# A change to a kernel

A Trainium2 kernel in Tile for eight cores. Each change is traced through the code before it is run; then its result is given, and at the end why.

## The inputs

From the reference program:

~~~python
D_MODEL = 1024
BATCH = 1
SEQ = 1024
DEPTH = 2
CHUNK = 64
HEAD_DIM = 64
A_Q_HEADS = 8
A_KV_HEADS = 2
A_WINDOW = 128
A_WINDOW_CHUNKS = A_WINDOW // CHUNK
B_HEADS = 8
SB_BLOCK = 128
C_HEADS = 16
C_LEFT_CHUNKS = 8
C_REL_CLIP = 256
C_REL_SIZE = (CHUNK - 1) + C_REL_CLIP + 1
T5_BUCKETS = 32
T5_MAX_DIST = 128
N_GROUPS = 4
EXPERTS_PER_GROUP = 8
N_EXPERTS = N_GROUPS * EXPERTS_PER_GROUP
D_EXPERT = 512
MOE_TOP_K = 2
MOE_BLOCK = 128
DEEPNORM_ALPHA = (2 * DEPTH) ** 0.25
DEEPNORM_BETA = (8 * DEPTH) ** -0.25
LN_EPS = 1e-5
NEG_INF = -1e30
N_EVEN = (DEPTH + 1) // 2
N_ODD = DEPTH // 2
A_Q_W = A_Q_HEADS * HEAD_DIM
A_KV_W = A_KV_HEADS * HEAD_DIM
B_W = B_HEADS * HEAD_DIM
AB_SPLIT_SIZES = (A_Q_W, A_KV_W, A_KV_W, B_W, B_W, B_W)
AB_IN = sum(AB_SPLIT_SIZES)
AB_OUT = A_Q_W + B_W
C_W = C_HEADS * HEAD_DIM
kernel_name = "hybrid_swa_stickbreak_chunkattn_hmoe"
_drawn_inputs = setup_float32
def setup_float32(seed: int = 0) -> dict:
    key = jax.random.key(0)
    ks = jax.random.split(key, 18)
    f32 = jnp.float32
    nrm = lambda k, shape, sc: jax.random.normal(k, shape, f32) * sc
    return {
        "x": nrm(ks[0], (BATCH, SEQ, D_MODEL), 1.0),
        "ab_w_in": nrm(ks[1], (N_EVEN, D_MODEL, AB_IN), D_MODEL ** -0.5),
        "ab_w_out": nrm(ks[2], (N_EVEN, AB_OUT, D_MODEL), AB_OUT ** -0.5 * DEEPNORM_BETA),
        "ab_sinks": nrm(ks[3], (N_EVEN, A_Q_HEADS), 0.5),
        "t5_bias": nrm(ks[4], (T5_BUCKETS, A_Q_HEADS), 0.5),
        "c_w_in": nrm(ks[5], (N_ODD, D_MODEL, 3 * C_W), D_MODEL ** -0.5),
        "c_w_out": nrm(ks[6], (N_ODD, C_W, D_MODEL), C_W ** -0.5 * DEEPNORM_BETA),
        "c_rel_bias": nrm(ks[7], (N_ODD, C_HEADS, C_REL_SIZE), 0.5),
        "ln_gain": 1.0 + nrm(ks[8], (DEPTH, 2, D_MODEL), 0.02),
        "ln_bias": nrm(ks[9], (DEPTH, 2, D_MODEL), 0.02),
        "moe_w_group": nrm(ks[10], (DEPTH, D_MODEL, N_GROUPS), D_MODEL ** -0.5),
        "moe_b_group": nrm(ks[11], (DEPTH, N_GROUPS), 0.01),
        "moe_w_router": nrm(ks[12], (DEPTH, N_GROUPS, D_MODEL, EXPERTS_PER_GROUP), D_MODEL ** -0.5),
        "moe_b_router": nrm(ks[13], (DEPTH, N_GROUPS, EXPERTS_PER_GROUP), 0.01),
        "moe_w_gate": nrm(ks[14], (DEPTH, N_EXPERTS, D_MODEL, D_EXPERT), D_MODEL ** -0.5),
        "moe_w_up": nrm(ks[15], (DEPTH, N_EXPERTS, D_MODEL, D_EXPERT), D_MODEL ** -0.5),
        "moe_w_down": nrm(ks[16], (DEPTH, N_EXPERTS, D_EXPERT, D_MODEL), D_EXPERT ** -0.5 * DEEPNORM_BETA),
    }
def setup_float32(seed=0):
    import zlib
    import numpy as np
    out = dict(_drawn_inputs(seed))
    spreads = {}
    factors = {'ab_sinks': 25.416,
     'c_rel_bias': 2.957,
     'moe_b_group': 17.033,
     'moe_b_router': 7.258,
     't5_bias': 2.956}
    for name, (base, spread) in spreads.items():
        noise = np.random.default_rng([zlib.crc32(name.encode()), seed]).standard_normal(out[name].shape)
        drawn = base * np.exp(spread * noise) if base else spread * noise
        out[name] = jnp.asarray(drawn.astype(out[name].dtype))
    for name, factor in factors.items():
        out[name] = (out[name] * factor).astype(out[name].dtype)
    return out
def setup_inputs():
    return {k: jnp.asarray(v).astype(jnp.bfloat16) for k, v in setup_float32(0).items()}
~~~

## The kernel

This version passes the check below. Parts that the changes do not touch are left out, as marked.

~~~python
import numpy as np
import ml_dtypes
import concourse.bass as bass
import concourse.tile as tile
from concourse import mybir
from concourse.libnrt import (
    TRN2_NUM_CORES_PER_NODE as NODE,
    PhysicalAddress,
    get_dma_mask_from_physical,
    logical_to_physical_core_id,
)
from concourse.kernels.custom_comms.mesh import (
    tile_mesh_alltoall_device,
    tile_mesh_einops_device,
)
ACT = mybir.ActivationFunctionType
ALU = mybir.AluOpType
AX = mybir.AxisListType
BF = mybir.dt.bfloat16
F32 = mybir.dt.float32
F16 = mybir.dt.float16
U32 = mybir.dt.uint32
RG = [list(range(8))]
NEG = -1e30
ALPHA = float((2 * 2) ** 0.25)
EPS = 1e-5
IA = 1.0 / ALPHA
C = 24
NE = 4
M = NE * C
def input_shard_spec():
    return {}
def _t5_bucket(rel):
    nb, max_exact = 16, 8
    ret = np.where(rel > 0, nb, 0)
    n = np.abs(rel)
    nf = np.maximum(n, 1).astype(np.float32)
    large = max_exact + (
        np.log(nf / np.float32(max_exact)) / np.float32(np.log(128 / max_exact)) * np.float32(nb - max_exact)
    ).astype(np.int32)
    large = np.minimum(large, nb - 1)
    return ret + np.where(n < max_exact, n, large)
def _constants():
    p = np.arange(128)
    ident = np.eye(128)
    tri = -(p[:, None] >= p[None, :]).astype(np.float32)
    nones = -np.ones((128, 128))
    upper = (p[:, None] < p[None, :]).astype(np.float32)
    anti = (p[:, None] + p[None, :] == 127).astype(np.float32)
    onehot = np.zeros((128, 384))
    r = np.arange(383)
    onehot[_t5_bucket(r - 255), r] = 1.0
    return np.concatenate([ident, tri, nones, upper, anti, onehot], axis=1).astype(ml_dtypes.bfloat16)
def kernel(tc, ins, outs):
# ... lines 55 to 58 left out
    def enter(guard):
        obj = guard.__enter__()
        ctx.append(guard)
        return obj
# ... lines 63 to 68 left out
    def open_wide(name):
        wide[0] = tc.psum_pool(name=name, bufs=1)
        return wide[0].__enter__()
    def close_wide():
        wide[0].__exit__(None, None, None)
    psum = [open_wide("wide0")]
    def pbank(shape, dtype=F32, name="pbank"):
        return psum1.tile(shape, dtype, name=name, tag="b1", bufs=2)
    def pbig(shape, dtype=F32, name="pbig"):
        return psum[0].tile(shape, dtype, name=name, tag="big", bufs=3)
    def after(inst, *others):
        for o in others:
            tc.add_manual_dep(
                inst.ins,
                o.ins.name,
                mybir.DependencyInfo(mybir.DependencyClass.Sync, mybir.DependencyReason.DATA),
                reason="bulk loads behind the small ones",
            )
    def act_set(name, pin=True):
        ins_ = nc.scalar.preload_act_table_set(name)
        if pin:
            tc.keep_in_program_order(ins_)
        return ins_
    def warm(n, scratch=None):
        if scratch is None:
            scratch = pbank([128, 512], name="warm")[:]
        for _ in range(n):
            nc.tensor.matmul(scratch, lhsT=zero[:, 0:128], rhs=zero[:, 0 : scratch.shape[1]], start=True, stop=True, skip_group_check=True)
    zero = const.tile([128, 512], BF, name="zero")
# ... lines 98 to 100 left out
    fence = []
    def evac(dst, src, scale=None):
        flip[0] ^= 1
        if flip[0]:
            if scale is None:
                nc.vector.tensor_copy(dst, src)
            else:
                nc.vector.tensor_scalar_mul(dst, src, scale)
        elif scale is None:
            nc.scalar.copy(dst, src)
        else:
            nc.scalar.mul(dst, src, scale)
    cst = const.tile([128, 1024], BF, name="cst")
    table = nc.inline_tensor(_constants(), name="cst_table")
    def load_constants(lo, hi):
        nc.sync.dma_start(out=cst[:, lo:hi], in_=table[:, lo:hi])
    load_constants(0, 128)
    ident, tri, nones, upper, anti = (cst[:, i * 128 : (i + 1) * 128] for i in range(5))
    oh5 = cst[0:32, 640 : 640 + 383]
    dram = enter(tc.tile_pool(name="dram", bufs=1, space=bass.MemoryType.DRAM))
    ph0 = tc.sbuf_pool(name="ph0", bufs=1)
    p0 = ph0.__enter__()
    wo = p0.tile([128, 8, 1024], BF, name="wo")
    qkA = p0.tile([64, 8, 2, 128], BF, name="qkA")
    qkB = p0.tile([128, 8, 2, 128], BF, name="qkB")
    v = p0.tile([128, 8, 128], BF, name="v")
    yT = p0.tile([128, 1024], BF, name="yT")
# ... lines 128 to 130 left out
    xT = p0.tile([128, 8, 128], BF, name="xT")
    sendA = p0.tile([64, 8, 2, 128], BF, name="sendA")
    sendB = p0.tile([128, 8, 2, 128], BF, name="sendB")
    sendV = p0.tile([128, 8, 128], BF, name="sendV")
    w_ab = ins["ab_w_in"][0].rearrange("(t p) n -> p t n", p=128)
    t5c = const.tile([32, 1], BF, name="t5c")
    nc.scalar.dma_start(out=t5c[:], in_=ins["t5_bias"][:, bass.ds(pid, 1)])
    sink = const.tile([128, 1], BF, name="sink")
    nc.scalar.dma_start(out=sink[:], in_=ins["ab_sinks"][0:1, bass.ds(pid, 1)].partition_broadcast(128))
    xown = const.tile([128, 1024], BF, name="xown")
    nc.sync.dma_start(out=xown[:], in_=x_in[0, bass.ds(pid * 128, 128), :])
    def load_wab(name, lo, n):
        t = p0.tile([128, 8, n], BF, name=name)
        nc.sync.dma_start(out=t[:], in_=w_ab[:, :, lo : lo + n])
        return t
# ... lines 146 to 150 left out
    w_qa = p0.tile([128, 8, 512], BF, name="w_qa")
    rel = const.tile([128, 2, 3], BF, name="rel")
# ... lines 153 to 160 left out
    def before(block):
        nc.gpsimd.affine_select(
            out=block, in_=block, pattern=[[1, 128]], compare_op=ALU.is_gt, fill=0.0, base=0, channel_multiplier=-1
        )
    t5b = const.tile([32, 128], BF, name="t5b")
    nc.gpsimd.tensor_copy(t5b[:], t5c[:].to_broadcast([32, 128]))
    sinkf = const.tile([128, 1], F32, name="sinkf")
    nc.gpsimd.tensor_copy(sinkf[:], sink[:])
    wr = const.tile([128, 2, 8, 40], BF, name="wr")
    rb = const.tile([1, 2, 40], BF, name="rb")
    ones1 = const.tile([1, 128], BF, name="ones1")
# ... lines 172 to 183 left out
        dmas.append(nc.sync.dma_start(out=rb[:, l, 0:4], in_=ins["moe_b_group"][l : l + 1, :]))
# ... lines 185 to 190 left out
    nhalf = const.tile([128, 1], F32, name="nhalf")
    nc.vector.memset(nhalf[:], -0.5)
    iota = const.tile([128, 8 * M], F16, name="iota")
# ... lines 194 to 196 left out
    def load_ln(l, *behind, names=("ln_gain", "ln_bias")):
        for nm in names:
            lnt[nm] = keep.tile([128, 2, 1024], BF, name=nm)
            dma = nc.sync.dma_start(
                out=lnt[nm][:].rearrange("p k n -> p (k n)"),
                in_=ins[nm][l : l + 1].rearrange("o k n -> o (k n)").partition_broadcast(128),
            )
            after(dma, *behind)
    last_load = []
    def expert_weights(nm, l, e):
        return ins[nm][l, bass.ds(e, 1)].rearrange("o (t p) f -> p (o t) f", p=128)
    def load_weights(l, experts, *behind, parts=3):
        tiles = []
        last_load.clear()
        for e in experts:
            g = pools[e // 2].tile([128, 8, 512], BF, name="wg", tag="wg")
            u = pools[e // 2].tile([128, 8, 512], BF, name="wu", tag="wu")
            d = pools[e // 2].tile([128, 4, 1024], BF, name="wd", tag="wd")
            tiles.append((g, u, d))
            load_parts(l, e, tiles[-1], (0, 1, 2)[:parts], *behind)
        return tiles
    def load_parts(l, e, tiles, which, *behind):
        for k in which:
            nm = ("moe_w_gate", "moe_w_up", "moe_w_down")[k]
            dma = nc.sync.dma_start(out=tiles[k][:], in_=expert_weights(nm, l, e * 8 + pid))
            after(dma, *behind)
            last_load.append(dma)
    def load_wc(j, *behind):
        tag = ("wg", "wu", "wd")[j % 3]
        t = wpool.tile([128, 4, 1024] if tag == "wd" else [128, 8, 512], BF, name=tag, tag=tag)
        view = t[:].rearrange("p a b -> p (a b)").rearrange("p (t n) -> p t n", n=512)
        col = (1024, 1536, 0, 512, 2048, 2560)[j]
        dma = nc.sync.dma_start(out=view, in_=w_c[:, :, col : col + 512])
        after(dma, *behind)
        last_load.append(dma)
        wc1.append(view)
    def toeplitz(name, vec, width, n):
        buf = dram.tile([128, width], BF, name=name + "_d")
        nc.sync.dma_start(out=buf[:], in_=vec)
        res = const.tile([128, n], BF, name=name)
        b = buf[:]
        src = bass.AP(b.tensor, b.offset + 127, [[width - 1, 128], [1, n]])
        fence.append(nc.sync.dma_start(out=res[:], in_=src))
        return res
    qdone = [None]
    def transposed_heads(w, cols, dst, which, scale=None, ps=None):
        if ps is None:
            ps = pbank([128, 4, 128], name="heads")
# ... lines 245 to 277 left out
    def project_vb():
        ps = pbank([128, 8, 64], name="vb")
        for d in range(8):
            nc.tensor.matmul(
                ps[:].rearrange("p s n -> p (s n)"), lhsT=xT[:, d, :], rhs=w_vb[:, d, :], start=d == 0, stop=d == 7
            )
        nc.vector.tensor_copy(sendV[:, :, 64:128], ps[:])
    def bias_a():
        pv = pbig([128, 1024], name="pv")[:, 0:383]
        nc.tensor.matmul(pv, lhsT=t5b[:], rhs=oh5, start=True, stop=True)
        vec5 = p0.tile([128, 383], BF, name="vec5")
        nc.vector.tensor_copy(vec5[:], pv)
        biasA = toeplitz("biasA", vec5[:], 383, 256)
        return biasA
# ... lines 292 to 295 left out
    relb = keep.tile([128, 2, 3, 128], BF, name="relb")
    def bias_vectors():
        after(nc.gpsimd.tensor_copy(relb[:], rel[:].unsqueeze(3).to_broadcast([128, 2, 3, 128])), weighed[0])
    def bias_c():
        for h in range(2):
            vecc = keep.tile([128, 767], BF, name=f"vecc{h}")
# ... lines 302 to 312 left out
    with tc.manual_schedule(engines={mybir.EngineType.PE, mybir.EngineType.DVE, mybir.EngineType.Activation}):
        warm(7)
        pt = pbank([128, 8, 128], BF, name="pt")
# ... lines 316 to 318 left out
        warm(8, pbig([128, 1024], name="warm")[:, 0:512])
        transposed_heads(w_kb, 512, sendB[64:128], 1)
        warm(6, pbig([128, 1024], name="warm")[:, 0:512])
# ... lines 322 to 329 left out
        after(nc.sync.dma_start(out=w_qa[:], in_=w_ab[:, :, 0:512]), *sent)
# ... lines 331 to 333 left out
        warm(5, pbig([128, 1024], name="warm")[:, 0:512])
# ... lines 335 to 337 left out
    def load_wo(k, *behind):
        dma = nc.sync.dma_start(
            out=wo[64 * k : 64 * k + 64, :, :],
            in_=ins["ab_w_out"][0, 512 * k : 512 * k + 512, :].rearrange("(r p) n -> p r n", p=64),
        )
        after(dma, *behind)
    def load_rest(*behind):
        load_wo(1, *behind)
        load_router(0, *behind)
        weights.extend(load_weights(0, (0,), *behind, parts=2))
# ... lines 348 to 350 left out
    def slot_of(kb):
        return 1 + (kb + 1) % 2 if weighing and kb > 2 else kb % 3
    weighing = []
    def scores_b(kb, between=()):
        W = 1024 - 128 * kb
# ... lines 356 to 376 left out
    def b_softplus(kb, between=()):
        W = 1024 - 128 * kb
        scores_b(kb, between)
        z = zs[slot_of(kb)]
        s = p0.tile([128, W], BF, name=f"sp{kb}")
# ... lines 382 to 384 left out
        if kb < 7:
            tail = p0.tile([128, W - 128], BF, name=f"tail{kb}")
# ... lines 387 to 390 left out
    def b_weights(kb):
        W = 1024 - 128 * kb
# ... lines 393 to 411 left out
        w = p0.tile([128, W], BF, name=f"wB{kb}")
# ... lines 413 to 429 left out
    mx = p0.tile([128, 8], F32, name="mx")
    nmx = p0.tile([128, 8], F32, name="nmx")
    sums = p0.tile([128, 8], F32, name="sums")
    esk = p0.tile([128, 8], F32, name="esk")
    pA = p0.tile([128, 8, 256], BF, name="pA")
    def a_scores(ps, i, j):
        lo = 0 if i else 128
        nc.tensor.matmul(
            ps[:, j, lo:256],
            lhsT=qkA[:, i, 0, :],
            rhs=qkA[:, i - 1 + lo // 128 : i + 1, 1, :],
            start=j == 0,
            stop=j == 1,
            skip_group_check=True,
        )
    def a_bias(ps, i2):
        sA = p0.tile([128, 2, 256], F32, name="sA", tag="sA", bufs=3)
# ... lines 447 to 471 left out
    def a_transpose(i4):
        pt = pbank([128, 4, 2, 128], BF, name="ptA")
        for j in range(4):
            i = 4 * i4 + j
            for k in range(2):
                nc.tensor.transpose(pt[:, j, k, :], pA[:, i, k * 128 : (k + 1) * 128], ident)
        ptS = p0.tile([128, 4, 2, 128], BF, name="ptS", tag="ptS", bufs=2)
        nc.vector.tensor_copy(ptS[:], pt[:])
        return ptS
    def a_values(i4, ptS):
        po = pbank([128, 512], name="poA")
        for j in range(4):
            i = 4 * i4 + j
            dst = po[0:64, j * 128 : (j + 1) * 128]
            if i > 0:
                nc.tensor.matmul(dst, lhsT=v[:, i - 1, 0:64], rhs=ptS[:, j, 0, :], start=True, stop=False)
            nc.tensor.matmul(dst, lhsT=v[:, i, 0:64], rhs=ptS[:, j, 1, :], start=i == 0, stop=True)
        nc.vector.tensor_scalar_mul(yT[0:64, i4 * 512 : (i4 + 1) * 512], po[0:64, :], IA)
    def a_pair(i2):
        ps = pbank([128, 2, 256], name="psA")
        return ps, [lambda z, j=j: a_scores(ps, 2 * i2 + j, j) for j in range(2)]
    with tc.manual_schedule(engines={mybir.EngineType.PE, mybir.EngineType.Activation}):
# ... lines 494 to 515 left out
        def a_begin(i2):
            ps, parts = a_pair(i2)
            for f in parts:
                f(None)
            if i2 == 0:
                for rows, cols in ((slice(0, 64), slice(0, 64)), (slice(0, 64), slice(192, 256)), (slice(64, 128), slice(0, 128))):
                    after(nc.vector.memset(biasA[rows, cols], NEG), *softplus0)
            sA.append(a_bias(ps, i2))
# ... lines 524 to 558 left out
    def a2a_and_project(y, wo_tile, resid):
        yR = keep.tile([128, 8, 128], BF, name="yR")
        tile_mesh_alltoall_device(
            tc, yR[:], y[:].rearrange("p (s f) -> p s f", s=8), replica_groups=RG
        )
        mix = []
        with tc.manual_schedule(engines={mybir.EngineType.PE}):
            scratch = pbig([128, 1024], name="warm")[:, 0:512]
            for _ in range(6):
                sending[0] = nc.tensor.matmul(
                    scratch, lhsT=zero[:, 0:128], rhs=y[:, 512:1024], start=True, stop=True, skip_group_check=True
                )
            if biasC:
                warm(6, scratch)
            else:
                bias_c()
            for h in range(2):
                m = pbank([128, 512], name="mix")
                cols = slice(h * 512, (h + 1) * 512)
                nc.tensor.matmul(m[:], lhsT=ident, rhs=resid[:, cols], start=True, stop=False)
                for r in range(8):
                    mm = nc.tensor.matmul(m[:], lhsT=yR[:, r, :], rhs=wo_tile[:, r, cols], start=False, stop=r == 7)
                    projected[0] = mm
                mix.append(m)
            warm(13, pbig([128, 1024], name="warm")[:, 0:512])
        return mix
    def layer_norm(mix, li):
        gain, shift = lnt["ln_gain"][:, li % 2, :], lnt["ln_bias"][:, li % 2, :]
        stats = keep.tile([128, 2, 6], F32, name="ln_st")
        for h in range(2):
            nc.vector.bn_stats(stats[:, h, :], mix[h][:])
        mv = keep.tile([128, 2], F32, name="ln_mv")
        nc.vector.bn_aggr(mv[:], stats[:])
        rstd = keep.tile([128, 1], F32, name="ln_rs")
        nc.vector.tensor_scalar_add(rstd[:], mv[:, 1:2], EPS / (ALPHA * ALPHA))
        nc.gpsimd.tensor_tensor(rstd[:], rstd[:], nhalf[:], op=ALU.pow)
        tmp = keep.tile([128, 1024], F32, name="ln_t")
        yb = keep.tile([128, 1024], BF, name="ln_b", bufs=2)
        with tc.manual_schedule(engines={mybir.EngineType.DVE}):
# ... lines 598 to 603 left out
    def transpose_tokens(pool, yb, name):
        yt = pool.tile([128, 8, 128], BF, name=name)
        for h in range(2):
            pt = pbank([128, 4, 128], BF, name="ptT")
            for d in range(4):
                o = (4 * h + d) * 128
                nc.tensor.transpose(pt[:, d, :], yb[:, o : o + 128], ident)
            if h == 0:
                nc.scalar.copy(yt[:, 0:4, :], pt[:])
            else:
                nc.vector.tensor_copy(yt[:, 4:8, :], pt[:])
        return yt
    slot0 = const.tile([128, 32], F32, name="slot0")
# ... lines 617 to 620 left out
    def overflow(pool, l, xb, xt, wt, idx, wts2, V2, cnt):
        I32 = mybir.dt.int32
        g, u, dn = wt
        cmax = pool.tile([1, 1], F32, name="cmax")
        nc.vector.reduce_max(out=cmax[:], in_=cnt[0:1].rearrange("p s e -> p (s e)"), axis=AX.X)
        cmi = pool.tile([1, 1], I32, name="cmi")
        nc.vector.tensor_copy(cmi[:], cmax[:])
        top = nc.values_load(cmi[0:1, 0:1], min_val=0, max_val=128, skip_runtime_bounds_check_because="a count of 128 tokens")
        with tc.If(top > C, preferred_fallthrough_block=False):
            over = pool.tile([128, 32], F32, name="over")
            nc.vector.tensor_sub(over[:], V2[:], slot0[:])
            nc.vector.tensor_scalar(over[:], over[:], float(C), None, op0=ALU.is_ge)
            wov = pool.tile([128, 34], F32, name="wov")
            junk2 = pool.tile([128, 32], F32, name="junk2")
# ... lines 635 to 643 left out
            extra = pool.tile([128, 1024], F32, name="extra")
            nc.vector.tensor_copy(extra[:], xb[:])
            hO = pool.tile([128, 4, 128], BF, name="hO")
            sgO = pool.tile([128, 128], BF, name="sgO")
            left = pool.tile([1, 34], I32, name="left")
            nc.vector.memset(left[:], 0)
            nc.vector.tensor_copy(left[0:1, 0:32].rearrange("p (e s) -> p s e", e=NE), cnt[0:1])
            with tc.For_i(0, 32, 1) as ex:
# ... lines 652 to 654 left out
                with tc.If(held > C, preferred_fallthrough_block=False):
                    for dst, nm in ((g, "moe_w_gate"), (u, "moe_w_up"), (dn, "moe_w_down")):
                        nc.sync.dma_start(out=dst[:], in_=expert_weights(nm, l, ex))
                    for m in range(4):
                        pgo = pbank([128, 2, 128], name="pgo")
                        for k, wk in enumerate((g, u)):
                            for d in range(8):
# ... lines 662 to 670 left out
                    for h in range(2):
                        c = slice(h * 512, (h + 1) * 512)
                        poo = pbank([128, 512], name="poo")
                        for m in range(4):
                            nc.tensor.matmul(poo[:], lhsT=hO[:, m, :], rhs=dn[:, m, c], start=m == 0, stop=m == 3)
                        nc.vector.scalar_tensor_tensor(
                            extra[:, c], poo[:], wov[:, 0:1], extra[:, c], op0=ALU.mult, op1=ALU.add
                        )
                wsh = pool.tile([128, 33], F32, name="wsh")
                nc.vector.tensor_copy(wsh[:], wov[:, 1:34])
                nc.vector.tensor_copy(wov[:, 0:33], wsh[:])
                lsh = pool.tile([1, 33], I32, name="lsh")
# ... lines 683 to 685 left out
    def moe(pool, l, xb, wts):
        half = 4 * M
        xs = [pool.tile([128, 8, half], BF, name=f"xs{k}") for k in range(2)]
        xr = [pool.tile([128, 8, half], BF, name=f"xr{k}") for k in range(2)]
        cnt = pool.tile([16, 8, NE], BF, name="cnt")
        cnr = pool.tile([16, 8, NE], BF, name="cnr")
        P = pool.tile([128, 8 * M], BF, name="P")
        P2 = pool.tile([128, 8 * M], BF, name="P2")
        Ps = pool.tile([128, 8 * M], BF, name="Ps")
        g8 = pool.tile([128, 8], F32, name="g8")
        pen = pool.tile([128, 4], F32, name="pen")
        em = pool.tile([128, 4, 8], F32, name="em")
        t8 = pool.tile([128, 8], F32, name="t8")
        ti = pool.tile([128, 8], U32, name="ti")
        E = pool.tile([128, 32], BF, name="E")
        idx = pool.tile([128, 2], F32, name="idx")
        V = pool.tile([128, 32], F32, name="V")
        V2 = pool.tile([128, 32], F32, name="V2")
        slot = pool.tile([128, 2], F32, name="slot")
        junk = pool.tile([128, 2, 32], F32, name="junk")
        ngm = pool.tile([128, 2], F32, name="ngm")
        gs = pool.tile([128, 1], F32, name="gs")
        ge = pool.tile([128, 4], F32, name="ge")
        e1 = pool.tile([128, 1], F32, name="e1")
        wts2 = pool.tile([128, 2], F32, name="wts2")
        den = pool.tile([128, 1], F32, name="den")
        V_ = nc.vector
        def move_shapes(e):
            nc.tensor.move_shape(
                [nc.tensor.shape_register(2 * e), nc.tensor.shape_register(2 * e + 1)],
                [[(1, n_e[e]), (C, 8)], [(1, n_e[e]), (half, 8)]],
            )
        with tc.manual_schedule(
            engines={mybir.EngineType.PE, mybir.EngineType.DVE, mybir.EngineType.Activation}
        ):
            xt = transpose_tokens(pool, xb, "x1T")
            pl = pbank([128, 40])
            nc.tensor.matmul(pl[:], lhsT=ones1[:], rhs=rb[:, l, :], start=True, stop=False)
            for d in range(8):
                nc.tensor.matmul(pl[:], lhsT=xt[:, d, :], rhs=wr[:, l, d, :], start=False, stop=d == 7)
            scratch = pbig([128, 1024], name="warm")[:, 0:512]
            warm(5, scratch)
            V_.max(g8[:], pl[:, 0:8])
            V_.tensor_scalar(pen[:], pl[:, 0:4], g8[:, 0:1], NEG, op0=ALU.is_lt, op1=ALU.mult)
            V_.tensor_add(
                em[:], pl[:, 8:40].rearrange("p (g e) -> p g e", g=4), pen[:].unsqueeze(2).to_broadcast([128, 4, 8])
            )
            emf = em[:].rearrange("p g e -> p (g e)")
            V_.max(t8[:], emf)
            V_.tensor_scalar(E[:], emf, t8[:, 1:2], None, op0=ALU.is_ge)
            pp = pbank([128, 64])
            nc.tensor.matmul(pp[:, 0:32], lhsT=upper, rhs=E[:], start=True, stop=True, skip_group_check=True)
            nc.tensor.matmul(pp[:, 32:64], lhsT=nones, rhs=E[:], start=True, stop=True, skip_group_check=True)
            warm(8, scratch)
            V_.max_index(ti[:], t8[:], emf)
            V_.tensor_copy(idx[:], ti[:, 0:2])
            V_.tensor_scalar(V[:], pp[:, 0:32], float(C), 8192.0, op0=ALU.is_ge, op1=ALU.mult)
            V_.scalar_tensor_tensor(V2[:], pp[:, 0:32], 0.0, slot0[:], op0=ALU.add, op1=ALU.add)
            V_.tensor_scalar_mul(ngm[:, 0:1], g8[:, 0:1], -1.0)
            V_.tensor_add(V[:], V[:], V2[:])
            V_.tensor_scalar_mul(ngm[:, 1:2], t8[:, 0:1], -1.0)
            for k in range(2):
                V_.scalar_tensor_tensor(
                    junk[:, k], iota[:, 0:32], idx[:, k : k + 1], V[:], op0=ALU.is_equal, op1=ALU.mult,
                    accum_out=slot[:, k : k + 1],
                )
            nc.scalar.mul(cnt[:], pp[0:16, 32:64].rearrange("p (e s) -> p s e", s=8), -1.0)
            nc.scalar.activation(ge[:], pl[:, 0:4], ACT.Exp, bias=ngm[:, 0:1], scale=1.0, accum_out=gs[:])
            nc.scalar.activation(e1[:], t8[:, 1:2], ACT.Exp, bias=ngm[:, 1:2], scale=1.0)
            act_set("silu_and_others", False)
            tile_mesh_alltoall_device(tc, cnr[:], cnt[:], replica_groups=RG, stream="counts")
            V_.tensor_scalar(P[:], iota[:], slot[:, 0:1], None, op0=ALU.is_equal)
            V_.tensor_scalar(P2[:], iota[:], slot[:, 1:2], None, op0=ALU.is_equal)
            V_.tensor_add(Ps[:], P[:], P2[:])
            most = pool.tile([1, NE], F32, name="most")
            rows_i = pool.tile([1, NE], mybir.dt.int32, name="rows_i")
            for d in range(8):
                pg = pbig([128, 1024], name="pg")
                for a, n in ((0, 512), (512, 8 * M - 512)):
                    hot = (P, P2) if d == 0 else (Ps,)
                    for one in hot:
                        nc.tensor.matmul(
# ... lines 768 to 772 left out
                        )
                dst = xs[d // 4][:, :, d % 4 * M : (d % 4 + 1) * M]
                src = pg[:, 0 : 8 * M].rearrange("p (s m) -> p s m", s=8)
                if d == 7:
                    packed = nc.scalar.copy(dst[:, 0:5], src[:, 0:5])
                    V_.tensor_copy(dst[:, 5:8], src[:, 5:8])
                elif d % 2 == 0:
                    nc.scalar.copy(dst, src)
                else:
                    V_.tensor_copy(dst, src)
                if d == 6:
                    nc.vector.reduce_max(out=most[:], in_=cnr[0:1].rearrange("p s e -> p e s"), axis=AX.X)
                    nc.vector.tensor_scalar(rows_i[:], most[:], float(C), 1.0, op0=ALU.min, op1=ALU.max)
# ... lines 786 to 793 left out
            n_e = []
            for e in range(NE):
                n_e.append(
                    nc.values_load(
                        rows_i[0:1, e : e + 1], engines=[mybir.EngineType.PE], min_val=1, max_val=C,
                        skip_runtime_bounds_check_because="clamped to 1..C just above",
                    )
                )
            move_shapes(0)
            xr4 = [x[:].rearrange("p s (d e c) -> p d e s c", d=4, e=NE) for x in xr]
            V_.tensor_scalar(den[:], e1[:], 1.0, gs[:], op0=ALU.add, op1=ALU.mult)
            V_.reciprocal(den[:], den[:])
            V_.tensor_scalar_mul(wts2[:, 0:1], den[:], IA)
            V_.tensor_mul(wts2[:, 1:2], wts2[:, 0:1], e1[:])
            Pw = Ps
            gathered = V_.tensor_scalar(Pw[:], P[:], wts2[:, 0:1], None, op0=ALU.mult)
            load_parts(l, 2, wts[2], (0, 1, 2)[1 - l :], gathered)
            load_parts(l, 3, wts[3], (0, 1), gathered)
            V_.tensor_scalar(P2[:], P2[:], wts2[:, 1:2], None, op0=ALU.mult)
            Po = pool.tile([128, 8 * M], BF, name="Po")
            parts = []
            for lo, n in ((0, 16), (16, 8)):
                part = Po[:, 32 * lo : 32 * (lo + n)]
                parts.append(part)
                a, b = (x[:].rearrange("p (s e c) -> p s e c", s=8, e=NE)[:, :, :, lo : lo + n] for x in (Pw, P2))
                V_.tensor_add(part.rearrange("p (e s c) -> p s e c", s=8, e=NE), a, b)
            PT = pool.tile([128, 2, NE, 128], BF, name="PT")
            pt = pbank([128, 2, NE, 128], BF, name="ptP")
            for k, rows in ((0, 128), (1, 64)):
                for e in range(NE):
                    nc.tensor.transpose(pt[0:rows, k, e, :], parts[k][:, e * rows : (e + 1) * rows], ident)
            nc.scalar.copy(PT[:, 0], pt[:, 0])
            nc.scalar.copy(PT[0:64, 1], pt[0:64, 1])
        rec = [pool.tile([128, NE, 1024], BF, name="rec0"), pool.tile([64, NE, 1024], BF, name="rec1")]
        hTs = {}
        acc3 = []
        def gate_up(e, m2):
            g, u, dn = wts[e]
            if m2 == 0:
                hTs[e] = pool.tile([128, 4, 8 * C], BF, name="hT", tag="hT", bufs=2)
            hT = hTs[e]
            pgu = acc3[m2][:].rearrange("p (k n) -> p k n", k=2)
            pgt, put = (pgu[:, k, 0 : 16 * C].rearrange("p (m s c) -> p m s c", m=2, s=8) for k in range(2))
            for ps, wt in ((pgt, g), (put, u)):
                for mm in range(2):
                    m = 2 * m2 + mm
                    for d in range(8):
                        gate = nc.tensor.matmul(
                            ps[:, mm].shape_from_register(nc.tensor.shape_register(2 * e)),
                            lhsT=wt[:, d, m * 128 : (m + 1) * 128],
                            rhs=xr4[d // 4][:, d % 4, e].shape_from_register(nc.tensor.shape_register(2 * e + 1)),
                            start=d == 0,
                            stop=d == 7,
                        )
            if e == 0 and m2 == 0:
                load_parts(l, 3, wts[3], (2,), gate)
                if l == 0:
                    for j in range(4):
                        load_wc(j, last_load[-1])
            sg = pool.tile([128, 2, 8, C], BF, name="sg", tag="sg", bufs=2)
            nc.scalar.activation(sg[:], pgt, ACT.Silu)
            for lo, n in ((0, 16), (16, 8)):
                for mm in range(2):
                    nc.vector.tensor_mul(
                        hT[:, 2 * m2 + mm, 8 * lo : 8 * (lo + n)].rearrange("p (s k) -> p s k", s=8),
                        sg[:, mm, :, lo : lo + n],
                        put[:, mm, :, lo : lo + n],
                    )
        def send(e, k, ob):
            tile_mesh_einops_device(
                tc,
                rec[k][:, e, :],
                ob[:],
                rearrange="R (S k) d -> S (R k) d",
                sizes={"S": 8},
                replica_groups=RG,
                stream=f"back{e % 2}{k}",
            )
        def down(e):
            dn, hT = wts[e][2], hTs[e]
            po = acc3[2]
            for h in range(2):
                for m in range(4):
                    nc.tensor.matmul(
                        po[:, h * 512 : (h + 1) * 512],
                        lhsT=hT[:, m, 0:128],
                        rhs=dn[:, m, h * 512 : (h + 1) * 512],
                        start=m == 0,
                        stop=m == 3,
                    )
            ob = pool.tile([128, 1024], BF, name="ob", tag="ob", bufs=2)
            nc.vector.tensor_copy(ob[:, 0:512], po[:, 0:512])
            nc.scalar.copy(ob[:, 512:1024], po[:, 512:1024])
            send(e, 0, ob)
            po2 = pbank([128, 512], name="po2")
            for m in range(4):
                for h in range(2):
                    nc.tensor.matmul(
                        po2[64 * h : 64 * h + 64, :],
                        lhsT=hT[:, m, 128:192],
                        rhs=dn[:, m, h * 512 : (h + 1) * 512],
                        start=m == 0,
                        stop=m == 3,
                        skip_group_check=True,
                    )
            ob2 = pool.tile([64, 1024], BF, name="ob2", tag="ob2", bufs=2)
            nc.vector.tensor_copy(ob2[:, 0:512], po2[0:64, :])
            nc.scalar.copy(ob2[:, 512:1024], po2[64:128, :])
            send(e, 1, ob2)
        with tc.manual_schedule(engines={mybir.EngineType.PE}):
            for k in range(3):
                acc3.append(pbig([128, 1024], name=f"acc{k}"))
                for h in range(2):
                    nc.tensor.matmul(acc3[k][:, 512 * h : 512 * h + 512], lhsT=zero[:, 0:128], rhs=zero[:], start=True, stop=True)
            warm(5, acc3[2][:, 0:512])
            for e in range(NE):
# ... lines 910 to 912 left out
                if e:
                    down(e - 1)
                gate_up(e, 1)
            mix = [acc3[0][:, 0:512], acc3[0][:, 512:1024]]
            halves = [slice(0, 512), slice(512, 1024)]
            def combine(e, h):
                for k, rows in ((0, 128), (1, 64)):
                    last = nc.tensor.matmul(
                        mix[h],
                        lhsT=PT[0:rows, k, e, :],
                        rhs=rec[k][:, e, halves[h]],
                        start=e == 0 and k == 0,
                        stop=False,
                        skip_group_check=True,
                    )
                return last
            for e in range(2):
                for h in range(2):
                    combine(e, h)
            down(NE - 1)
            for h in range(2):
                combined[0] = combine(2, h)
            warm(8, acc3[1][:, 0:512])
        overflow(pool, l, xb, xt, wts[3], idx, wts2, V2, cnt)
        with tc.manual_schedule(engines={mybir.EngineType.PE}):
            for h in range(2):
                nc.tensor.matmul(
                    mix[h], lhsT=ident, rhs=xb[:, halves[h]], start=False, stop=False, skip_group_check=True
                )
            for h in range(2):
                combine(3, h)
            if l == 0:
                warm(12, acc3[1][:, 0:512])
        return mix
    acc = a2a_and_project(yT, wo, xown)
    ph0b.__exit__(None, None, None)
# ... lines 949 to 952 left out
    weights.extend(load_weights(0, (1,), sending[0]))
    weights.extend(load_weights(0, (2,), projected[0], parts=1))
    weights.extend(load_weights(0, (3,), parts=0))
    x1b = layer_norm(acc, 0)
    with tc.sbuf_pool(name="moe0", bufs=1) as mp:
# ... lines 958 to 962 left out
    with tc.sbuf_pool(name="ph1", bufs=1) as p1:
        x2T = transpose_tokens(p1, x2b, "x2T")
        sends = [p1.tile([128, 8, 128], BF, name=n) for n in ("k_send", "q_send", "v_send")]
        tiles1 = [p1.tile([128, 8, 128], BF, name=n) for n in ("kT1", "qT1", "v1")]
        with tc.manual_schedule(
            engines={mybir.EngineType.PE, mybir.EngineType.DVE, mybir.EngineType.Activation}
        ):
            for i in range(3):
                for h in range(2):
                    if h == 0:
                        ps = pbig([128, 1024], name="qkv0")[:, 0:512].rearrange("p (s n) -> p s n", s=4)
                    else:
                        ps = pbank([128, 4, 128], name="qkv1")[:]
                    if i < 2:
                        for s in range(4):
                            for d in range(8):
# ... lines 979 to 984 left out
                                )
                    else:
                        for d in range(8):
                            nc.tensor.matmul(
# ... lines 989 to 993 left out
                            )
                    dst, src = sends[i][:, 4 * h : 4 * h + 4, :], ps
                    if i == 1:
                        qdone[0] = nc.scalar.mul(dst, src, 0.125)
                    elif h == 0:
                        nc.scalar.copy(dst, src)
                    else:
                        qdone[0] = nc.vector.tensor_copy(dst, src)
# ... lines 1002 to 1004 left out
        wo1 = p1.tile([128, 8, 1024], BF, name="wo1")
# ... lines 1006 to 1010 left out
        yT1 = p1.tile([128, 1024], BF, name="yT1")
        ytok = p1.tile([128, 8, 128], BF, name="ytok")
# ... lines 1013 to 1015 left out
        def blocks_of(i):
            return min(i, 4) + 1
        def c_scores(i):
            nk = blocks_of(i)
            W, t0 = 128 * nk, i - nk + 1
            for h in range(2):
                scores[i, h] = psum[0].tile([128, 1024], F32, name="psC", tag="s", bufs=2)
            sums1[i] = p1.tile([128, 2], F32, name="sm", tag="sm", bufs=4)
# ... lines 1024 to 1040 left out
        def c_softmax(i, h):
            W = 128 * blocks_of(i)
            neg = p1.tile([128, 640], F32, name="neg", tag="neg", bufs=3)
            nm = p1.tile([128, 1], F32, name="nm", tag="nm", bufs=4)
# ... lines 1045 to 1048 left out
            pb = p1.tile([128, 640], BF, name="pb", tag="pb", bufs=6)
# ... lines 1050 to 1053 left out
        def c_transpose(i, h):
            nk = blocks_of(i)
            if h:
                bank = psum[0].tile([128, 512], F32, name="ptC", tag="t", bufs=2)
            else:
                bank = pbank([128, 512], name="ptC")
            pt = bank[:, 0:320].bitcast(BF).rearrange("p (k q) -> p k q", k=5)
            for k in range(nk):
                nc.tensor.transpose(pt[:, k, :], probs[i, h][:, k * 128 : (k + 1) * 128], ident)
            pts = p1.tile([128, 5, 128], BF, name="pts", tag="pts", bufs=4)
            banks[i, h] = (bank, pts)
            return pts[:, 0:nk, :], pt[:, 0:nk, :]
        def c_values(i, h):
            nk = blocks_of(i)
            hs = slice(64 * h, 64 * h + 64)
            pts = banks[i, h][1]
            po = banks[i, 1][0][:, 320 + 64 * h : 384 + 64 * h]
            for k in range(nk):
                nc.tensor.matmul(
                    po, lhsT=pts[:, k, :], rhs=v[:, i - nk + 1 + k, hs],
                    start=k == 0, stop=k == nk - 1, skip_group_check=True,
                )
        def c_scale(i):
            po = banks[i, 1][0][:, 320:448].rearrange("p (h n) -> p h n", h=2)
            rs = sums1[i][:].unsqueeze(2).to_broadcast([128, 2, 64])
            nc.vector.scalar_tensor_tensor(
                ytok[:, i, :].rearrange("p (h n) -> p h n", h=2), po, IA, rs, op0=ALU.mult, op1=ALU.mult
            )
        def c_output(lo, hi, copy):
            pt = psum[0].tile([128, 1024], F32, name="ptY", tag="s", bufs=2)[:, 0:256].bitcast(BF)
            for j in range(lo, hi):
                nc.tensor.transpose(pt[:, (j - lo) * 128 : (j - lo + 1) * 128], ytok[:, j, :], ident)
            copy(yT1[:, lo * 128 : hi * 128], pt[:, 0 : (hi - lo) * 128])
# ... lines 1087 to 1124 left out
        weights.extend(load_weights(1, (2, 3), parts=0))
# ... lines 1126 to 1129 left out
    with tc.sbuf_pool(name="fin", bufs=1) as fp:
        fin = fp.tile([128, 8, 1024], BF, name="fin")
        rows = out[0].rearrange("(r p) n -> p r n", p=128)
# ... lines 1133 to 1159 left out
~~~

## The check

Each version is built for the chip and then run in the instruction-level simulator with its race detector on. The run must end, and the outputs must be finite and agree with the reference within bounds. A version can fail by a data race, a semaphore race, a deadlock, NaN or inf, wrong values, a read of memory that it has not written, or a refusal by the build. The simulator fills memory that was never written with NaN and refuses most reads of bytes that still belong to an earlier tile. Tile gives a tile its slot at its first write; tiles of one tag take their slots in the order in which the code first writes them, while other ready work may be reordered; a deadlock over slots is found when the kernel is built. The race detector takes semaphore waits and drains, with what follows from them, as order. Queue order serves between TensorE's matmuls and transposes, except in the row-tile case below; on another engine it does not order a compute instruction's write after an earlier compute instruction's read, whatever the distance. It also counts as data races, when nothing orders them, two engines on one PSUM bank and 32-partition quadrant, reads included; two matmuls from different row tiles of one tiling mode into one bank and quadrant; and two Pool instructions in which different Q7 cores both read or both write the same 16 partitions, the cores being counted from each operand's start partition. A wait on an engine's compute instruction covers its earlier compute instructions. Most reads of SBUF or PSUM bytes last written under another tensor's name are refused, padding included.

## Change 1, to the kernel above

~~~diff
--- before.py
+++ after.py
@@ -710,6 +710,15 @@
         wts2 = pool.tile([128, 2], F32, name="wts2")
         den = pool.tile([128, 1], F32, name="den")
         V_ = nc.vector
+        def count_columns(k, e, lo, hi):
+            return nc.values_load(
+                rows_i[0:1, k, e : e + 1], engines=[mybir.EngineType.PE], min_val=lo, max_val=hi,
+                skip_runtime_bounds_check_because="clamped to that range when computed",
+            )
+        def last_shape(k, e):
+            shape = nc.tensor.shape_register(4 * (k + 1) + e)
+            nc.tensor.move_shape([shape], [[(1, count_columns(k, e, 8, 512))]])
+            return shape
         def move_shapes(e):
             nc.tensor.move_shape(
                 [nc.tensor.shape_register(2 * e), nc.tensor.shape_register(2 * e + 1)],
@@ -757,8 +766,9 @@
             V_.tensor_scalar(P[:], iota[:], slot[:, 0:1], None, op0=ALU.is_equal)
             V_.tensor_scalar(P2[:], iota[:], slot[:, 1:2], None, op0=ALU.is_equal)
             V_.tensor_add(Ps[:], P[:], P2[:])
-            most = pool.tile([1, NE], F32, name="most")
-            rows_i = pool.tile([1, NE], mybir.dt.int32, name="rows_i")
+            most = pool.tile([1, 2, NE], F32, name="most")
+            full = pool.tile([1, 2, NE], F32, name="full")
+            rows_i = pool.tile([1, 3, NE], mybir.dt.int32, name="rows_i")
             for d in range(8):
                 pg = pbig([128, 1024], name="pg")
                 for a, n in ((0, 512), (512, 8 * M - 512)):
@@ -781,8 +791,11 @@
                 else:
                     V_.tensor_copy(dst, src)
                 if d == 6:
-                    nc.vector.reduce_max(out=most[:], in_=cnr[0:1].rearrange("p s e -> p e s"), axis=AX.X)
-                    nc.vector.tensor_scalar(rows_i[:], most[:], float(C), 1.0, op0=ALU.min, op1=ALU.max)
+                    nc.vector.reduce_max(out=most[:, 0], in_=cnr[0:1].rearrange("p s e -> p e s"), axis=AX.X)
+                    nc.vector.reduce_max(out=most[:, 1], in_=cnt[0:1].rearrange("p s e -> p e s"), axis=AX.X)
+                    nc.vector.tensor_scalar(rows_i[:, 0], most[:, 0], float(C), 1.0, op0=ALU.min, op1=ALU.max)
+                    nc.vector.tensor_scalar(full[:], most[:], 16.0, 504.0, op0=ALU.is_gt, op1=ALU.mult)
+                    nc.vector.tensor_scalar_add(rows_i[:, 1:3], full[:], 8.0)
                 if d % 4 == 3:
                     tile_mesh_alltoall_device(
                         tc, xr[d // 4][:], xs[d // 4][:], replica_groups=RG, stream=f"xs{d // 4}"
@@ -791,14 +804,7 @@
                 for bc in biasC:
                     after(nc.gpsimd.memset(bc[0:64, 576:640], NEG), packed)
                     after(nc.gpsimd.memset(bc[64:128, 0:64], NEG), packed)
-            n_e = []
-            for e in range(NE):
-                n_e.append(
-                    nc.values_load(
-                        rows_i[0:1, e : e + 1], engines=[mybir.EngineType.PE], min_val=1, max_val=C,
-                        skip_runtime_bounds_check_because="clamped to 1..C just above",
-                    )
-                )
+            n_e = [count_columns(0, e, 1, C) for e in range(NE)]
             move_shapes(0)
             xr4 = [x[:].rearrange("p s (d e c) -> p d e s c", d=4, e=NE) for x in xr]
             V_.tensor_scalar(den[:], e1[:], 1.0, gs[:], op0=ALU.add, op1=ALU.mult)
@@ -871,7 +877,22 @@
             )
         def down(e):
             dn, hT = wts[e][2], hTs[e]
-            po = acc3[2]
+            po, po2 = acc3[2:]
+            shape = last_shape(1, e)
+            for m in range(4):
+                for h in range(2):
+                    nc.tensor.matmul(
+                        po2[64 * h : 64 * h + 64, :].shape_from_register(shape),
+                        lhsT=hT[:, m, 128:192],
+                        rhs=dn[:, m, h * 512 : (h + 1) * 512].shape_from_register(shape),
+                        start=m == 0,
+                        stop=m == 3,
+                        skip_group_check=True,
+                    )
+            ob2 = pool.tile([64, 1024], BF, name="ob2", tag="ob2", bufs=2)
+            nc.vector.tensor_copy(ob2[:, 0:512], po2[0:64, :])
+            nc.scalar.copy(ob2[:, 512:1024], po2[64:128, :])
+            send(e, 1, ob2)
             for h in range(2):
                 for m in range(4):
                     nc.tensor.matmul(
@@ -885,27 +906,14 @@
             nc.vector.tensor_copy(ob[:, 0:512], po[:, 0:512])
             nc.scalar.copy(ob[:, 512:1024], po[:, 512:1024])
             send(e, 0, ob)
-            po2 = pbank([128, 512], name="po2")
-            for m in range(4):
-                for h in range(2):
-                    nc.tensor.matmul(
-                        po2[64 * h : 64 * h + 64, :],
-                        lhsT=hT[:, m, 128:192],
-                        rhs=dn[:, m, h * 512 : (h + 1) * 512],
-                        start=m == 0,
-                        stop=m == 3,
-                        skip_group_check=True,
-                    )
-            ob2 = pool.tile([64, 1024], BF, name="ob2", tag="ob2", bufs=2)
-            nc.vector.tensor_copy(ob2[:, 0:512], po2[0:64, :])
-            nc.scalar.copy(ob2[:, 512:1024], po2[64:128, :])
-            send(e, 1, ob2)
         with tc.manual_schedule(engines={mybir.EngineType.PE}):
             for k in range(3):
                 acc3.append(pbig([128, 1024], name=f"acc{k}"))
                 for h in range(2):
                     nc.tensor.matmul(acc3[k][:, 512 * h : 512 * h + 512], lhsT=zero[:, 0:128], rhs=zero[:], start=True, stop=True)
-            warm(5, acc3[2][:, 0:512])
+            acc3.append(pbank([128, 512], name="po2"))
+            nc.tensor.matmul(acc3[3][:], lhsT=zero[:, 0:128], rhs=zero[:], start=True, stop=True)
+            warm(4, acc3[2][:, 0:512])
             for e in range(NE):
                 if e:
                     move_shapes(e)
@@ -915,16 +923,26 @@
                 gate_up(e, 1)
             mix = [acc3[0][:, 0:512], acc3[0][:, 512:1024]]
             halves = [slice(0, 512), slice(512, 1024)]
+            shapes = {}
             def combine(e, h):
-                for k, rows in ((0, 128), (1, 64)):
-                    last = nc.tensor.matmul(
-                        mix[h],
-                        lhsT=PT[0:rows, k, e, :],
-                        rhs=rec[k][:, e, halves[h]],
-                        start=e == 0 and k == 0,
-                        stop=False,
-                        skip_group_check=True,
-                    )
+                nc.tensor.matmul(
+                    mix[h],
+                    lhsT=PT[:, 0, e, :],
+                    rhs=rec[0][:, e, halves[h]],
+                    start=e == 0,
+                    stop=False,
+                    skip_group_check=True,
+                )
+                if h == 0:
+                    shapes[e] = last_shape(2, e)
+                last = nc.tensor.matmul(
+                    mix[h].shape_from_register(shapes[e]),
+                    lhsT=PT[0:64, 1, e, :],
+                    rhs=rec[1][:, e, halves[h]].shape_from_register(shapes[e]),
+                    start=False,
+                    stop=False,
+                    skip_group_check=True,
+                )
                 return last
             for e in range(2):
                 for h in range(2):
~~~

### Trace

**Step 1. The hunks.**
- `count_columns(k, e, lo, hi)` loads `rows_i[0:1, k, e]` on PE. `last_shape(k, e)` writes shape register `4*(k+1)+e`.
- `most` becomes `[1,2,NE]`, `full` is new, and `rows_i` becomes `[1,3,NE]`.
- At `d == 6`, two maxima (from `cnr` and `cnt`) yield three rows of `rows_i`.
- `n_e` is built through `count_columns(0, e, 1, C)`.
- `down` computes the 64-row part first, with a register-sized column count, into `acc3[3]`. The send with `k=1` now precedes the one with `k=0`.
- The per-expert `pbank` `po2` is removed. One `po2` (tag `b1`) is taken before the expert loop and zeroed, and `warm(5` becomes `warm(4`.
- `combine` splits in two, and its second matmul has a register-sized column count.

**Step 2. The new scalars.** `most[:, 0]` is written from `cnr`, `most[:, 1]` from `cnt`, then `full[:]` reads both rows. Every byte of `most` has a writer. `full` is `(most > 16) * 504`, which is 0 or 504. Adding 8.0 gives 8 or 512, both exact in int32. `rows_i[:, 0]` and `rows_i[:, 1:3]` cover all three rows before any load. `cnt[0:1]` is written by `nc.scalar.mul(cnt[:], ...)`, earlier in the code. These are chained VectorE operations, and the Trainium skill warns that the engine's drain does not make a read after a write safe there. They are ordinary tile accesses, so Tile puts semaphores on them. Both values stay within the declared 8..512.

**Step 3. Is the threshold right?** The first part covers slots 0..15 per sender (`lo, n = 0, 16`), the second slots 16..23. A count of 16 fills slots 0..15 only, and 17 reaches slot 16. `is_gt` 16.0 therefore separates the two exactly.

**Step 4. Do sender and receiver agree?** Row 1 on core s is the maximum over source cores of what s received for expert e. Row 2 on source core r is the maximum over s of what r sent for local expert e.
- Say r sent 20 tokens to (s=3, e=1). Core 3 sees 20 in `cnr`, so row 1 is 512 and its `po2` is full. Core r sees 20 in `cnt`, so row 2 is 512 and it combines all columns. This agrees.
- Core 5 received at most 12 for e=1, so it computes 8 columns and sends the rest stale. Core r still multiplies those rows over 512 columns. The `PT[0:64,1,1]` rows for core 5 come from `Pw + P2` at slots 16..23, which no token of r occupies, so they are zero. The product is zero if the stale data is finite.
- Core r with 8 columns has no token above slot 15 for that e, so its whole second `PT` block is zero. Skipping 504 columns loses nothing.

**Step 5. Is the stale data finite and written?** Before the loop, `nc.tensor.matmul(acc3[3][:], lhsT=zero[:, 0:128], rhs=zero[:], start=True` writes all 128 partitions and 512 columns under the name `po2`. At e=0 with 8 columns, columns 8..511 are those zeros. At e=1 with 512 columns, all are results. At e=3 with 8 columns, 504 are e=1's or e=2's finite results. `ob2[:, 0:512]` and `ob2[:, 512:1024]` copy the full bank. A NaN from fresh memory is excluded by that zeroing line.

**Step 6. The written bits.** For a given h, `m == 0` starts and clears the bits of the bank on the two written quadrants, then writes 8 columns; m=1..3 accumulate on the same 8. Does the h=1 start clear h=0's bits? The Trainium skill's PSUM page states that the clear covers the bank on the written quadrants only: partitions 64..127 for h=1, 0..63 for h=0. The two groups stay separate. A clear leaves data, so columns 8..511 remain readable.
In `combine`, the first matmul at `e == 0` starts and writes all 512 columns of `mix[h]`. The second has `start=False` on 8 or 512 of them and accumulates. Later experts add as well. The `h == 0` call fills `shapes[e]` before h=1 uses it, for e=0,1, then 2, then 3.

**Step 7. Operands and shapes.** `shape` holds one pair `(1, count)`. The output `po2[64h:64h+64, :]` and `dn[:, m, 512h:...]` are both unit-step runs of up to 512, as are `mix[h]` and `rec[1][:, e, halves[h]]`. One register thus fits both sides. 512 fp32 columns equal one bank. `po, po2 = acc3[2:]` unpacks two entries, since `acc3` has four by the first `down`.

**Step 8. Shape registers.** The indices are 0..7 for `move_shapes`, 8..11 for k=1, and 12..15 for k=2, which are disjoint and total sixteen. How many exist, the Trainium skill does not say. Scalar loads of `rows_i` rise from 4 to 12 a layer on PE; the eight new ones are made just before use. This remains an open build risk.

**Step 9. Slots and banks.** Tag `big` holds three 4 KiB tiles, six banks; tag `b1` holds two, in all eight. The `b1` order is the two `ptT`, `pl`, `pp`, `ptP`, `po2`, then the overflow's `pgo` and `poo`. `po2` takes the slot of `pl`, whose readers (`g8`, `pen`, `em`, `ge`) precede it. No printed line in the expert loop takes another `b1` tile. The last use of `po2` is the pair of copies in `down(3)`, ahead of `overflow`, so the slot comes free without a cycle. Parts of `overflow` are left out, but the printed `pbank` calls follow that use.

**Step 10. Races on the persistent bank.** In `down(1)`, the matmul writes `po2` while `ob2` copies of e=0 could be in flight. Fresh slots formerly separated these; now one tile does, and Tile tracks the write after read with semaphores on it. VectorE reads partitions 0..63 and ScalarE 64..127, which are different quadrants. All TensorE writes here have K=128, so no different row tiles meet in that bank. The second `combine` matmul keeps its K=64 operand, into the same bank as a K=128 one; these are different tile sizes rather than two row tiles of one tiling mode.

**Step 11. Sends and waits.** `back{e%2}1` and `back{e%2}0` are separate streams, and every core swaps the order alike. `combine(e)` still reads `rec[0]` and `rec[1]` as tiles, the first needing `ob`. No wait for `combine(0..1)` depends on `down(3)`. The load in `last_shape(2, 3)` sits after `overflow` and needs only `rows_i`, long finished. No cycle arises.

**Step 12. Weighing.** No fault follows from the printed lines. The riskiest new access is the full-bank read of `po2` after an 8-column write, closed by the zeroing matmul on `acc3[3][:]`. The remaining doubt is the register supply at build time. The forecast is a pass.

Verdict before the run: it passes the check (chance of passing: 84 in 100).

### Result

The version was refused by the build.

~~~text
AssertionError: this matmul with shape_from_register operands is refused. Verified on hardware, with 128 partitions in rhs and in out at tile_position (0, 0): bf16 without a perf_mode; fp8 DoubleRow / DoubleRowSwInterleave without is_transpose. Got perf_mode=None, rhs dtype bfloat16, 128 partitions in rhs and 64 in out at (0, 0), is_transpose=false on TRN2
~~~

## Trying a fix

The message refuses a register-shaped matmul unless rhs and out both have 128 partitions at (0, 0). Its "128 partitions in rhs and 64 in out" fits `down`: `lhsT=hT[:, m, 128:192]` has 64 columns, so `po2[64 * h : 64 * h + 64, :]` has 64 partitions, and h=1 also starts at 64. The added `.shape_from_register(shape)` set it off. The second matmul of `combine` has the same slip on the other side: `PT[0:64, 1, e, :]` and `rec[1]` give 64 rhs partitions. A repair that keeps the register-sized column counts must supply 128 on each side. Columns 64:192 of `hT` do so, with the wanted rows in partitions 64..127 and one bank per half. `rec1` and `PT` need rows 64..127 present and zero, which keeps both register-sized matmuls.

~~~diff
--- before.py
+++ after.py
@@ -825,4 +825,5 @@
                 V_.tensor_add(part.rearrange("p (e s c) -> p s e c", s=8, e=NE), a, b)
             PT = pool.tile([128, 2, NE, 128], BF, name="PT")
+            V_.memset(PT[64:128, 1], 0.0)
             pt = pbank([128, 2, NE, 128], BF, name="ptP")
             for k, rows in ((0, 128), (1, 64)):
@@ -831,5 +832,6 @@
             nc.scalar.copy(PT[:, 0], pt[:, 0])
             nc.scalar.copy(PT[0:64, 1], pt[0:64, 1])
-        rec = [pool.tile([128, NE, 1024], BF, name="rec0"), pool.tile([64, NE, 1024], BF, name="rec1")]
+        rec = [pool.tile([128, NE, 1024], BF, name=f"rec{k}") for k in range(2)]
+        nc.vector.memset(rec[1][64:128], 0.0)
         hTs = {}
         acc3 = []
@@ -869,5 +871,5 @@
             tile_mesh_einops_device(
                 tc,
-                rec[k][:, e, :],
+                rec[k][0 : (128, 64)[k], e, :],
                 ob[:],
                 rearrange="R (S k) d -> S (R k) d",
@@ -878,11 +880,11 @@
         def down(e):
             dn, hT = wts[e][2], hTs[e]
-            po, po2 = acc3[2:]
+            po, *po2 = acc3[2:]
             shape = last_shape(1, e)
             for m in range(4):
                 for h in range(2):
                     nc.tensor.matmul(
-                        po2[64 * h : 64 * h + 64, :].shape_from_register(shape),
-                        lhsT=hT[:, m, 128:192],
+                        po2[h][:].shape_from_register(shape),
+                        lhsT=hT[:, m, 64:192],
                         rhs=dn[:, m, h * 512 : (h + 1) * 512].shape_from_register(shape),
                         start=m == 0,
@@ -891,6 +893,6 @@
                     )
             ob2 = pool.tile([64, 1024], BF, name="ob2", tag="ob2", bufs=2)
-            nc.vector.tensor_copy(ob2[:, 0:512], po2[0:64, :])
-            nc.scalar.copy(ob2[:, 512:1024], po2[64:128, :])
+            nc.vector.tensor_copy(ob2[:, 0:512], po2[0][64:128, :])
+            nc.scalar.copy(ob2[:, 512:1024], po2[1][64:128, :])
             send(e, 1, ob2)
             for h in range(2):
@@ -912,6 +914,7 @@
                 for h in range(2):
                     nc.tensor.matmul(acc3[k][:, 512 * h : 512 * h + 512], lhsT=zero[:, 0:128], rhs=zero[:], start=True, stop=True)
-            acc3.append(pbank([128, 512], name="po2"))
-            nc.tensor.matmul(acc3[3][:], lhsT=zero[:, 0:128], rhs=zero[:], start=True, stop=True)
+            for k in range(2):
+                acc3.append(pbank([128, 512], name=f"po2{k}"))
+                nc.tensor.matmul(acc3[3 + k][:], lhsT=zero[:, 0:128], rhs=zero[:], start=True, stop=True)
             warm(4, acc3[2][:, 0:512])
             for e in range(NE):
@@ -938,5 +941,5 @@
                 last = nc.tensor.matmul(
                     mix[h].shape_from_register(shapes[e]),
-                    lhsT=PT[0:64, 1, e, :],
+                    lhsT=PT[:, 1, e, :],
                     rhs=rec[1][:, e, halves[h]].shape_from_register(shapes[e]),
                     start=False,
~~~

Both register-sized forms now have 128 partitions in rhs and out. The two `po2` banks fill tag `b1` exactly, after the readers of `pp` and `ptP` and before `overflow`. Columns 64..191 of `hT` are all written, and both banks are zeroed. The zero rows add nothing to `combine`; `rec1` takes no more bytes per partition. Risks left are the shape register supply, the receive into part of `rec1`, and a left-out `b1` user. A pass is likelier than not. Chance of passing: 77 in 100.

The patched version passed the check.

The run confirms that the build accepts both register-sized forms, with register indices up to 15, and that the values hold; the patched version was not run on a chip. The fault is cured and the change kept. Both `b1` banks stay held through the expert loop, and rows 0..63 of each `po2` result are discarded. No run tested the `down` or `combine` hunks alone. The patch zeroes rows 64..127 of both `PT` and `rec1`; for a zero product, one of the two has to be zero and the other only written and finite.

## Why change 1 failed

The deciding rule comes from the message: a bf16 matmul without a `perf_mode` may take `shape_from_register` operands with 128 partitions in both rhs and out at (0, 0). In its printed lines, the kernel before the change used register shapes only in `gate_up`, which has that form; its 64-partition matmuls in `down` and `combine` had fixed shapes. No program exists for the refused version.

The trace in hindsight. Step 7 went wrong. It passed the register-shaped operands because "One register thus fits both sides" and "512 fp32 columns equal one bank". It checked the free dimension alone. The printed code showed a contrast: the only earlier use printed, in `gate_up`, filled all partitions of rhs and out, while the two new uses did not. That marked a new operand form, though the rule itself appears only in the message.

Step 10 noted the `combine` operand's K=64 but tested it only for bank conflicts.

Step 8 put the build risk on the number of registers. The patched version keeps all its indices, 0 to 15, and builds. Step 12 carried the error of step 7 on: it named the full-bank read of `po2` the riskiest access and left only the register supply in doubt at build time, so the operands' partition counts were never weighed as a build risk. The refused build never tested the value arguments in steps 2 to 6. The patched version keeps the threshold, the agreement of sender and receiver, and the zeroing before the loop, and it passes; the argument in step 6 that two halves can share one bank is no longer used there.

To carry over. When a change puts `shape_from_register` on another bf16 matmul, count the partitions of rhs and out as well as the columns: the form that the build accepts here has 128 in both at (0, 0).
